# A change to a kernel

A Trainium2 kernel in raw Bass. Each change is traced through the code before it is run; then its result is given, and at the end why.

## The inputs

From the reference program:

~~~python
D_MODEL = 1024
BATCH = 1
SEQ = 1024
DEPTH = 1
CHUNK = 64
HEAD_DIM = 64
EPS = 1e-6
ROPE_THETA = 10000.0
A_HEADS = 4
A_LEFT_CHUNKS = 8
A_BAND = (A_LEFT_CHUNKS + 1) * CHUNK
REL_CLIP = 128
B_HEADS = 4
IDX_HEADS = 4
IDX_DIM = 64
TOPK_MAX = 256
Q_BLOCK = 128
C_WIDTH = 512
C_BLOCKS = 8
C_BLOCK_DIM = C_WIDTH // C_BLOCKS
C_CONV = 4
LRU_C = 8.0
N_BRANCH = 3
A_WIDTH = A_HEADS * HEAD_DIM
B_WIDTH = B_HEADS * HEAD_DIM
MIX_WIDTH = A_WIDTH + B_WIDTH + C_WIDTH
D_FF = -(-8 * D_MODEL // (3 * 256)) * 256
IN_SPLITS = (A_WIDTH, A_WIDTH, A_WIDTH,
             B_WIDTH, B_WIDTH, B_WIDTH,
             IDX_HEADS * IDX_DIM, IDX_DIM, IDX_HEADS,
             C_WIDTH, C_WIDTH,
             N_BRANCH * D_MODEL)
D_IN = sum(IN_SPLITS)
DEPTH_2 = 2
GRID_W = 64
CTX_LEN = 256
NEG = -1e30
ROPE_DIM = 64
A_HEADS_2 = 8
A_KV_HEADS = 2
A_HEAD_DIM = ROPE_DIM
A_WINDOW = 128
B_HEAD_DIM = ROPE_DIM
C_HEADS = 4
C_Q_RANK = 256
C_KV_RANK = 128
C_NOPE_DIM = 128
C_ROPE_DIM = ROPE_DIM
def setup_inputs(seed=0):
    out = dict(first_inputs(seed))
    for name, value in second_inputs(seed + 1).items():
        if name != "x":
            out[name + "_2"] = value
    return out
def setup_inputs(seed=0):
    import zlib
    import numpy as np
    out = dict(_drawn_inputs(seed))
    spreads = {}
    factors = {'g_mix': 4.74,
     'qk_gain_a': 8.0,
     'rel_bias': 8.0,
     'qk_gain_b': 8.0,
     'g_idx_k': 8.0,
     'conv_b': 2.806,
     'lru_ba': 8.0,
     'lru_bx': 8.0,
     'b_gate': 8.0,
     'g_ffn': 3.933,
     'ev_norm_g_2': 8.0,
     'ev_b_ada_2': 3.501,
     'ev_a_sink_2': 8.0,
     'ev_b_lambda_2': 8.0,
     'ev_b_subln_g_2': 8.0,
     'od_norm_g_2': 8.0,
     'od_b_ada_2': 5.267,
     'od_c_q_norm_g_2': 8.0,
     'od_c_kv_norm_g_2': 8.0,
     'od_d_rpb_2': 64.0,
     'final_norm_g_2': 9.018}
    for name, (base, spread) in spreads.items():
        noise = np.random.default_rng([zlib.crc32(name.encode()), seed]).standard_normal(out[name].shape)
        drawn = base * np.exp(spread * noise) if base else spread * noise
        out[name] = jnp.asarray(drawn.astype(out[name].dtype))
    for name, factor in factors.items():
        out[name] = (out[name] * factor).astype(out[name].dtype)
    return out
~~~

## The kernel

This version passes the check below. Parts that the changes do not touch are left out, as marked.

~~~python
import numpy as np
import concourse.bass as bass
from concourse import mybir
F = mybir.dt.float32
R = mybir.dt.float32r
ACT = mybir.ActivationFunctionType
ALU = mybir.AluOpType
AX = mybir.AxisListType
P = 128
T = 1024
TC = 1280
EPS = 1e-6
NEG = -1e30
OUT_OF_RANGE = -3.0e38
TAKEN = -3.3e38
FFN_GROUPS = [4, 4, 4, 4, 3, 3]
CH1 = [(0, 512), (512, 512)]
CH2 = [(0, 512), (512, 512), (1024, 256)]
def weight_tiles():
    tiles = [("iq0", 8, 128), ("iq1", 8, 128), ("ikw", 8, 68)]
    for j in range(4):
        tiles += [(f"cx{j}", 8, 128), (f"cy{j}", 8, 128)]
# ... lines 23 to 63 left out
def weight_offsets():
    at, out = 0, {}
    for name, kt, m in weight_tiles():
        out[name] = (at, kt, m)
        at += P * kt * m
    return out, at
VECS = [("g_mix", 8), ("aq_g", 1), ("ak_g", 1), ("bq_g", 1), ("bk_g", 1), ("ik_g", 1), ("conv_w", 16),
# ... lines 71 to 73 left out
CONSTS = [("ident", 128), ("o1024", 128), ("o64", 128), ("o256", 128), ("o128", 128), ("swap32", 128),
          ("swap16", 128), ("win", 384), ("col", 64)]
def offsets(table):
    at, out = 0, {}
    for name, n in table:
        out[name] = (at, n)
        at += n
    return out, at
class Tok:
    def __init__(self, sem, value=None):
        self.sem, self.value, self.wanted = sem, value, False
class Slot:
    def __init__(self, sem):
        self.sem, self.count = sem, 0
class Queue:
    def __init__(self, sem):
        self.sem, self.items, self.last = sem, [], None
    def wait(self, *toks):
        for t in toks:
            if isinstance(t, (list, tuple)):
                self.wait(*t)
            elif t is not None:
                t.wanted = True
                self.items.append((None, t))
    def op(self, fn, *waits):
        self.wait(*waits)
        t = Tok(self.sem)
        self.items.append((fn, t))
        self.last = t
        return t
    def dma(self, out, in_, slot, *waits):
        self.wait(*waits)
        slot.count += 16
        t = Tok(slot.sem, slot.count)
        self.items.append((lambda e: e.dma_start(out, in_), t))
        return t
    def number(self):
        n = 0
        for fn, t in self.items:
            if fn is not None and t.sem is self.sem and t.wanted:
                n += 1
                t.value = n
# ... lines 116 to 129 left out
    def __init__(self, nc):
        self.nc, self.at, self.n, self.marks = nc, (nc.sbuf_base + 63) // 64 * 64, 0, []
    def __call__(self, shape, dt=F):
        size = 4
        for s in shape[1:]:
            size *= s
        t = self.nc.alloc_sbuf_tensor_at(f"m{self.n}", list(shape), dt, offset=self.at)
        self.n += 1
        self.at += (size + 63) // 64 * 64
        assert self.at <= self.nc.sbuf_usable_end, (self.at, self.nc.sbuf_usable_end)
        return t
    def __enter__(self):
        self.marks.append(self.at)
        return self
    def __exit__(self, *a):
        self.at = self.marks.pop()
    def over(self, at):
        self.marks.append(self.at)
        self.at = at
        return _Over(self)
class _Over:
    def __init__(self, mem):
        self.mem = mem
    def __enter__(self):
        return self.mem
    def __exit__(self, *a):
        self.mem.at = self.mem.marks.pop()
def build(nc, w, vec_d, cst_d, tab_d, xT, ctxT, biasA, biasD, lruw, out):
    W_AT, _ = weight_offsets()
    V_AT, NVEC = offsets(VECS)
    C_AT, NCST = offsets(CONSTS)
    sems = {}
    def sem(name):
        sems[name] = nc.alloc_semaphore(name)
        return sems[name]
    PE, A, V, G, SP = (Queue(sem(f"s_{n}")) for n in ("pe", "act", "dve", "pool", "sp"))
# ... lines 166 to 169 left out
    PS = nc.alloc_psum_tensor("PS", [P, 4096], F)
    x1_d = nc.dram_tensor("x1_scratch", [8, P, T], F, kind="Internal").ap()
    y_d = nc.dram_tensor("y_scratch", [8, P, TC], F, kind="Internal").ap()
    g_d = nc.dram_tensor("g_scratch", [24, P, T], F, kind="Internal").ap()
    def move(out_ap, in_ap, *waits, q=None):
        q = q or G
        pool = free_slots if q is G else hw_slots
        s = pool[0]
        pool.append(pool.pop(0))
        if s.count:
            q.wait(Tok(s.sem, s.count))
        t = q.dma(out_ap, in_ap, s, *waits)
        pending.append(t)
        return t
    def barrier():
        lasts = [q.last for q in (PE, A, V, G) if q.last is not None]
        for q in (PE, A, V, G):
            q.wait(*[t for t in lasts if t is not q.last], *pending)
        pending.clear()
    bank_free = [[] for _ in range(8)]
    turn, fill_turn = [0], [0]
    def bank(b):
        return PS[:, 512 * b:512 * b + 512]
    def take(first=0, n=6):
        b = first + turn[0] % n
        turn[0] += 1
        PE.wait(*bank_free[b])
        return b
    def fill_bank(banks):
        if not banks:
            return take()
        b = banks[fill_turn[0] % len(banks)]
        fill_turn[0] += 1
        PE.wait(*bank_free[b])
        return b
    h_at = mem.at
    Hh = mem([P, 8, TC], R)
    Hl = mem([P, 8, TC], R)
    NRAW, NSPL = 2, 2
# ... lines 209 to 214 left out
    tabs = mem([P, 2, T])
# ... lines 216 to 219 left out
    nsink = mem([P, 8])
    def vc(name, i=0, n=1):
        a = V_AT[name][0] + i
        return vec[:, a:a + n]
    def cc(name, r=P, n=None):
        a, m = C_AT[name]
        return cst[0:r, a:a + (n or m)]
# ... lines 227 to 233 left out
    def w_load(upto):
        while st["load"] < min(upto, len(order)):
            i = st["load"]
            name, kt, m = order[i]
            s = i % NRAW
            at = W_AT[name][0]
            loaded[i] = SP.dma(raw[s][:, 0:kt * m],
                               w[at:at + P * kt * m].rearrange("(p c) -> p c", p=P), raw_slot[s], *raw_free[s])
            st["load"] += 1
# ... lines 243 to 260 left out
        _, kt, m = order[i]
# ... lines 262 to 266 left out
            def release(tok):
                raw_free[r] = [tok]
            return (lambda k: raw[r][:, k * m:(k + 1) * m]), kt, release
        s, toks = parts[i]
        PE.wait(*toks)
        def release(tok):
            spl_free[s] = [tok]
        return (lambda k: (whi[s][:, k * m:(k + 1) * m], wlo[s][:, k * m:(k + 1) * m])), kt, release
    def mm3(o, L, Rr, start, stop):
        PE.op(lambda e: e.matmul(o, L[0], Rr[0], start=start, stop=False))
        PE.op(lambda e: e.matmul(o, L[0], Rr[1], start=False, stop=False))
        return PE.op(lambda e: e.matmul(o, L[1], Rr[0], start=False, stop=stop))
    def mm(o, L, Rr, start=True, stop=True):
        return PE.op(lambda e: e.matmul(o, L, Rr, start=start, stop=stop))
    def linear_steps(name, rhs, chunks, evac, rows=P, banks=None):
        get, kt, release = w_get(name)
        for n, (t0, tn) in enumerate(chunks):
            b = fill_bank(banks)
            o = bank(b)[0:rows, 0:tn]
            for k in range(kt):
                tok = mm3(o, get(k), rhs(k, t0, tn), k == 0, k == kt - 1)
                if k == kt - 1:
                    bank_free[b] = evac(o, t0, tn, tok)
                    if n == len(chunks) - 1:
                        release(tok)
                yield
    def linear(*args, **kw):
        for _ in linear_steps(*args, **kw):
            pass
    class Fill:
        def __init__(self, jobs, steps):
            self.jobs, self.left, self.done = jobs, steps, 0
        def pull(self, n):
            for _ in range(n):
                if next(self.jobs, self) is self:
                    self.left = 0
                    return
                self.left, self.done = max(0, self.left - 1), self.done + 1
        def drain(self):
            for _ in self.jobs:
                pass
            self.left = 0
    h_ready = {}
    def h_rhs(k, t0, tn):
        PE.wait(*h_ready.get((k, t0), []))
        return Hh[:, k, t0:t0 + tn], Hl[:, k, t0:t0 + tn]
    def act(out_, in_, f, *waits, **kw):
        return A.op(lambda e: e.activation(out_, in_, f, **kw), *waits)
    def split(hi, lo, src, *waits):
        t1 = A.op(lambda e: e.copy(hi, src), *waits)
        t2 = V.op(lambda e: e.tensor_tensor(lo, src, hi.bitcast(F), ALU.subtract), *waits, t1)
        return [t1, t2]
    def tt(out_, a, b, op, *waits, q=None):
        return (q or V).op(lambda e: e.tensor_tensor(out_, a, b, op), *waits)
    def ts(out_, a, s1, s2, o0, o1, *waits):
        if s2 is None:
            return V.op(lambda e: e.tensor_scalar(out_, a, s1, None, o0), *waits)
        return V.op(lambda e: e.tensor_scalar(out_, a, s1, s2, o0, o1), *waits)
    def stt(out_, a, s, b, o0, o1, *waits, q=None):
        return (q or V).op(lambda e: e.scalar_tensor_tensor(out=out_, in0=a, scalar=s, in1=b, op0=o0, op1=o1), *waits)
    def root(rs, ps, tok):
        n = rs.shape[0]
        t = act(rs, ps, ACT.Sqrt, tok, bias=epst[0:n, 0:1])
        return V.op(lambda e: e.reciprocal(rs, rs), t), t
    class Squares:
        def __init__(self, rs, sq):
            self.rs, self.sq = rs, sq
            self.free, self.n, self.t = [[] for _ in sq], 0, {}
        def add(self, c, x, tn, *waits):
            r = self.rs[c][:, 0:tn]
            if c not in self.t:
                self.t[c] = act(r, x, ACT.Square, *waits)
                return
            i = self.n % len(self.sq)
            self.n += 1
            q = self.sq[i][:, 0:tn]
            t = act(q, x, ACT.Square, *waits, self.free[i])
            self.t[c] = tt(r, r, q, ALU.add, self.t[c], t)
            self.free[i] = [self.t[c]]
    def norm_bufs(ns, nr, nt, pieces=None):
        pieces = pieces or [mem([P, 512]) for _ in range(ns + nr + nt)]
        return pieces[0:ns], pieces[ns:ns + nr], pieces[ns + nr:ns + nr + nt]
    def norm_split(src, kt, ones, chunks, g, shift, ready, hi, lo, bufs, sums=None):
        sq, rs, tmp = bufs
        if sums is None:
# ... lines 352 to 356 left out
        for c, (t0, tn) in enumerate(chunks):
# ... lines 358 to 362 left out
        for c, (t0, tn) in enumerate(chunks):
# ... lines 364 to 368 left out
        for c, (t0, tn) in enumerate(chunks):
# ... lines 370 to 392 left out
    with mem:
        mem([P, 7872])
        low_end = mem.at
        X = mem([P, 8, T])
        bufs = [norm_bufs(2, 1, 3) for _ in CH1]
# ... lines 398 to 404 left out
    for q in (PE, A, V, G):
        q.wait(*t_c, t_e)
    def copy_to(dst, scale=1.0):
        toks = []
        def evac(o, t0, tn, tok):
            d = dst(t0, tn)
            if scale == 1.0:
                t = A.op(lambda e: e.copy(d, o), tok)
            else:
                t = A.op(lambda e: e.mul(d, o, scale), tok)
            toks.append(t)
            return [t]
        evac.toks = toks
        return evac
    def post(items, bufs, between=None, after=()):
        work = [(it, t0, tn) for it in items for t0, tn in it[2]]
        out_t, old = [], list(after)
        deep = len(bufs) // 2
        for w0 in range(0, len(work), deep):
# ... lines 424 to 429 left out
            normed = [c for c in batch if c["gain"] is not None]
            for c in normed:
                t = act(c["x"], c["z"], ACT.Square, *c["t"], *old)
                PE.wait(t)
                c["b"] = take()
                c["o"] = bank(c["b"])[0:c["rows"], 0:c["tn"]]
                c["m"] = mm(c["o"], cc("o64", c["rows"], c["rows"]), c["x"])
            if normed and between:
                between()
            for c in normed:
                t, ta = root(c["x"], c["o"], c["m"])
                bank_free[c["b"]] = [ta]
                c["t"] = [stt(c["z"], c["z"], c["gain"][0:c["rows"], :], c["x"], ALU.mult, ALU.mult, t, *c["t"])]
            for c in batch:
                if c["swap"]:
                    PE.wait(*c["t"])
                    b = take()
                    o = bank(b)[0:c["rows"], 0:c["tn"]]
                    m = mm(o, cc(c["swap"], c["rows"], c["rows"]), c["z"])
                    cos, sin = (tabs[0:c["rows"], i, c["t0"]:c["t0"] + c["tn"]] for i in range(2))
                    tg = tt(c["x"], c["z"], cos, ALU.mult, *c["t"], *old, q=G)
                    tv = tt(c["y"], o, sin, ALU.mult, m, *old)
                    bank_free[b] = [tv]
                    c["t"] = [tg, tv, m]
            if between:
                between()
            last = []
            for c in batch:
                if c["swap"]:
                    c["t"] = [tt(c["z"], c["x"], c["y"], ALU.add, *c["t"])]
                last += split(c["hi"], c["lo"], c["z"], *c["t"])
            old = last
            out_t += last
        return out_t
    def to_token_major(z, tiles, parts_, z_toks):
        out_t = []
        for _ in token_major_steps(z, tiles, parts_, z_toks, None, out_t):
            pass
        return out_t
    def token_major_steps(z, tiles, parts_, z_toks, banks, out_t):
        PE.wait(*z_toks)
        for k0 in range(0, tiles, 4):
            n = min(4, tiles - k0)
            b = fill_bank(banks)
            for i in range(n):
                o = PS[:, 512 * b + 128 * i:512 * b + 128 * i + 128]
                src = z[:, (k0 + i) * 128:(k0 + i) * 128 + 128]
                m = PE.op(lambda e, o=o, src=src: e.transpose(o, src, ident))
            o = PS[:, 512 * b:512 * b + 128 * n].rearrange("p (a c) -> p a c", c=128)
            t_h = [act(vh[:, k0:k0 + n, c0:c0 + fn], o[:, :, f0:f0 + fn], ACT.Copy, m)
                   for vh, _, c0, f0, fn in parts_]
            bank_free[b] = [tt(vl[:, k0:k0 + n, c0:c0 + fn], o[:, :, f0:f0 + fn],
                               vh[:, k0:k0 + n, c0:c0 + fn].bitcast(F), ALU.subtract, *t_h)
                            for vh, vl, c0, f0, fn in parts_]
            out_t += bank_free[b]
            yield
    def post_steps(items, bufs, banks, done):
        n, free = 0, [[] for _ in bufs]
        for z, chunks, gain, swap, toks in items:
            for t0, tn in chunks:
                i = n % len(bufs)
                n += 1
                zc, x, t = z[:, t0:t0 + tn], bufs[i][:, 0:tn], list(toks)
                if gain is not None:
                    t1 = act(x, zc, ACT.Square, *t, free[i])
                    yield
                    PE.wait(t1)
                    b = fill_bank(banks)
                    o = bank(b)[:, 0:tn]
                    m = mm(o, cc("o64"), x)
                    t1, ta = root(x, o, m)
                    bank_free[b] = [ta]
                    t = free[i] = [stt(zc, zc, gain, x, ALU.mult, ALU.mult, t1, *t)]
                    yield
                if swap and t0 < T:
                    PE.wait(*t)
                    b = fill_bank(banks)
                    o = bank(b)[:, 0:tn]
                    m = mm(o, cc(swap), zc)
                    cos, sin = (tabs[:, a, t0:t0 + tn] for a in range(2))
                    tg = tt(zc, zc, cos, ALU.mult, m, *t, q=G)
                    tv = tt(x, o, sin, ALU.mult, m, free[i])
                    bank_free[b] = [tv]
                    t = free[i] = [tt(zc, zc, x, ALU.add, tg, tv)]
                    yield
                done += t
    class Attention:
        def __init__(self, s_banks, pt_banks, o_banks, fill_banks, width, npt=2, second=0):
            self.s_at = [512 * b[0] for b in s_banks]
            self.s_banks, self.pt_banks, self.o_banks, self.fill_banks = s_banks, pt_banks, o_banks, fill_banks
            self.E = [mem([P, width]) for _ in range(4 + second)]
            self.second = second
            self.S = [mem([P, 8]) for _ in range(4 + second)]
            self.pth = [mem([P, 512], R) for _ in range(npt)]
            self.ptl = [mem([P, 512], R) for _ in range(npt)]
            self.npt = npt
            ne = len(self.E)
            self.e_free = [[] for _ in range(ne)]
            self.e_unread = [False] * ne
            self.pt_free = [[] for _ in range(self.npt)]
            self.ns = self.nb = self.nr = self.np = 0
            self.n_e = [0, 0]
        def start(self):
            self.s_free = [[t for b in banks for t in bank_free[b]] for banks in self.s_banks]
            self.todo, self.behind = [], None
        def qk(self, f):
            s = f["s"] = self.ns % len(self.s_at)
            self.ns += 1
            out_ = []
            for c0, cn, terms in f["chunks"]:
                at = self.s_at[s] + c0
                while cn:
                    m = min(cn, 512 - at % 512)
# ... lines 543 to 547 left out
        def soft1(self, f):
# ... lines 549 to 551 left out
            while self.e_unread[e]:
                self.step()
            f["e"], free = e, self.e_free[e]
            E, S = self.E[e], self.S[e]
            f["E"], f["S"] = E, S
            f["pad_t"] = []
            for c in f.get("pads", ()):
                pad = E[:, c:c + 128]
                f["pad_t"].append(G.op(lambda e_: e_.memset(pad, 0.0), *free))
            V.wait(f["tok"], free)
            scale, pieces = f.get("scale", 1.0), f["pieces"]
            base = self.s_at[f["s"]]
            mt, f["exp"] = [], []
            for a, (c0, n, e0, bias) in enumerate(pieces):
                src, d = PS[:, base + c0:base + c0 + n], E[:, e0:e0 + n]
                if bias is None:
                    neg = len(pieces) == 1 and scale == 1.0
                    o = S[:, 0:1] if neg else S[:, 1 + a:2 + a]
                    mt.append(self.reduce(o, src, neg))
# ... lines 571 to 582 left out
        def reduce(self, o, src, neg):
            return V.op(lambda e: e.tensor_reduce(o, src, AX.X, ALU.max, negate=neg))
        def biased(self, d, src, bias, o):
            return V.op(lambda e: e.tensor_tensor_reduce(d, src, bias, 1.0, OUT_OF_RANGE, ALU.add, ALU.max, o))
        def soft2(self, f):
            S, scale = f["S"], f.get("scale", 1.0)
            A.wait(f["nm_t"], self.e_free[f["e"]])
            et = []
            for d, src, a in f["exp"]:
                et.append(act(d, src, ACT.Exp, bias=S[:, 0:1], scale=scale, accum_out=S[:, 3 + a:4 + a]))
            self.s_free[f["s"]] = [f["mt"][-1], et[-1]]
            if "sink" in f:
                et.append(act(S[:, 5:6], vc("sink", f["sink"]), ACT.Exp, bias=S[:, 0:1]))
            f["et"] = et
        def soft3(self, f):
            S, E = f["S"], f["E"]
# ... lines 599 to 628 left out
        def queue(self, u):
# ... lines 630 to 636 left out
            O = PS[:, 512 * ob:512 * ob + 256]
            st_ = {}
            def turn_over(g):
# ... lines 640 to 642 left out
                self.nb += 1
                PE.wait(*bank_free[b])
                i = 0
                for e0, _, _ in groups[g]:
# ... lines 647 to 659 left out
            def multiply(g):
                r, (hi_t, lo_t) = st_[g]
                PE.wait(hi_t)
                if g == 0:
                    PE.wait(*bank_free[ob])
                last = g == len(groups) - 1
                for i, (_, vh, vl) in enumerate(groups[g]):
# ... lines 667 to 676 left out
            def step_of(g):
                def fn():
                    turn_over(g)
                    if self.behind:
                        self.behind()
                    self.behind = lambda: multiply(g)
                return fn
            self.todo += [step_of(g) for g in range(len(groups))]
        def turn(self, o, s):
            return PE.op(lambda e: e.transpose(o, s, ident))
        def step(self):
            self.todo.pop(0)()
# ... lines 689 to 752 left out
        def finish(self, late):
            u, f = late
            self.soft3(f)
            if f is u["fronts"][-1]:
                while self.todo:
                    self.step()
                self.queue(u)
    class Keys:
        def __init__(self, hi, lo, p0, p1, a):
            self.hi, self.lo, self.p0, self.p1, self.a = hi, lo, p0, p1, a
        def __call__(self, n):
            return self.hi[self.p0:self.p1, self.a:self.a + n], self.lo[self.p0:self.p1, self.a:self.a + n]
        def after(self, n):
            return Keys(self.hi, self.lo, self.p0, self.p1, self.a + n)
    def pair(hi, lo, p0, p1, a, n):
        return hi[p0:p1, a:a + n], lo[p0:p1, a:a + n]
    def s_start(n):
        return 128 if n % 512 == 128 and n > 512 else 0
    def y_store(j, yt, n, *waits):
        return move(y_d[j][:, 0:n], yt[:, 0:n], *waits)
    for c, (t0, tn) in enumerate(CH1):
# ... lines 774 to 788 left out
    with mem:
        score = [mem([P, 128 * (b + 1)]) for b in range(8)]
        with mem:
# ... lines 792 to 824 left out
            for b in range(2, 8):
                n = 128 * (b + 1)
                sc = score[b]
                for h in range(4):
# ... lines 829 to 831 left out
                    for x_ in banks:
                        PE.wait(*bank_free[x_])
                    for c0 in range(0, n, 512):
                        cn = min(512, n - c0)
# ... lines 836 to 850 left out
        with mem:
# ... lines 852 to 890 left out
            for b in (6, 7):
                PE.wait(*bank_free[b])
            m_order = [(kind, m_) for kind in ("od",) for m_ in range(24)]
            def modulate(n):
                for kind, m_ in m_order[:n]:
                    get, kt, release = w_get(f"{kind[0]}a{m_}")
                    for k in range(8):
                        m = mm(PS[:, 512 * m_bank[kind] + 2 * m_:512 * m_bank[kind] + 2 * m_ + 2], get(k),
                               csil[:, 2 * k:2 * k + 2], k == 0, k == 7)
                    release(m)
                del m_order[:n]
                return m
            e_slot, e_load, e_done = [Slot(sem(f"s_e{i}")) for i in range(6)], [], []
            def e_fetch(upto):
                while len(e_load) < min(upto, 24):
                    n = len(e_load)
                    at_ = W_AT[f"ea{n}"][0]
                    e_load.append(SP.dma(ring[n % 6][:, :], w[at_:at_ + P * 1024].rearrange("(p c) -> p c", p=P),
                                         e_slot[n % 6], *e_done[n - 6:n - 5] if n >= 6 else []))
            def modulate_first(n):
                PE.wait(e_load[n])
                for k in range(8):
                    m = mm(PS[:, 512 * m_bank["ev"] + 2 * n:512 * m_bank["ev"] + 2 * n + 2],
                           ring[n % 6][:, 128 * k:128 * k + 128], csil[:, 2 * k:2 * k + 2], k == 0, k == 7)
                e_done.append(m)
                e_fetch(n + 6)
# ... lines 917 to 922 left out
                    def ev_s(o, t0, tn, tok):
                        g_t.append(act(gd[:, t0:t0 + tn], o, ACT.Sigmoid, tok, gf, bias=vc("b_gate", 8 * i + d)))
                        return [g_t[-1]]
# ... lines 926 to 941 left out
            t = ts(sa[:, :], sa[:, :], 0.0, None, ALU.max, None, t)
            t = stt(sd_[:, :], sd_[:, :], 2.0, sa[:, :], ALU.mult, ALU.add, t)
            t = ts(c8[:, :], sd_[:, :], -8.0, None, ALU.mult, None, t)
            t_s = [ts(nc8[:, :], sd_[:, :], 8.0, None, ALU.mult, None, t), t]
# ... lines 946 to 950 left out
            for c in range(4):
                s = c
                tg = act(gl[c][:, :], gl[c][:, :], ACT.Gelu_apprx_tanh, gl_t[c])
                A.wait(prev_scan)
                t = ts(u[:, :], xc[s][:, 0:T], vc("conv_w", c), vc("conv_b", c), ALU.mult, ALU.add, *xc_t[c], prev_scan)
                for j in range(1, 4):
                    t = stt(u[:, :], xc[s][:, j:j + T], vc("conv_w", 4 * j + c), u[:, :], ALU.mult, ALU.add, t)
                m_t = modulate(6)
                PE.wait(t, t_l)
                for w_i, (dst, bn) in enumerate(((r, "lru_ba"), (i_, "lru_bx"))):
                    for t0, tn in CH1:
                        b = take()
                        m = mm(bank(b), lw[:, c, w_i, :], u[:, t0:t0 + tn])
                        ts_ = act(dst[:, t0:t0 + tn], bank(b), ACT.Sigmoid, m, bias=vc(bn, c))
                        bank_free[b] = [ts_]
                ta = act(a_[:, :], r[:, :], ACT.Exp, ts_, scale=c8[:, c:c + 1])
                tth = act(th[:, :], r[:, :], ACT.Tanh, scale=nc8[:, c:c + 1])
                t = tt(i_[:, :], i_[:, :], u[:, :], ALU.mult, ts_)
                t1 = tt(r[:, :], a_[:, :], a_[:, :], ALU.mult, ta, tth)
                t1 = stt(r[:, :], r[:, :], 1.0, th[:, :], ALU.add, ALU.mult, t1, tth)
                t2 = act(r[:, :], r[:, :], ACT.Sqrt, t1)
                t = tt(i_[:, :], i_[:, :], r[:, :], ALU.mult, t, t2)
                t = V.op(lambda e: e.tensor_tensor_scan(th[:, :], a_[:, :], i_[:, :], 0.0, ALU.mult, ALU.add), t, ta)
                t = tt(yc[:, :], th[:, :], gl[s][:, :], ALU.mult, t, tg, t_y)
                prev_scan = t
                t_y = y_store(4 + c, yc, T, t)
            st["lo"] = V
            for kind in ("ev", "od"):
                b, (mod, gs) = m_bank[kind], mods[kind]
                o = PS[:, 512 * b:512 * b + 48].rearrange("p (a c) -> p a c", c=2)
                bb = vc(f"{kind}_b", 0, 24).rearrange("p (a c) -> p a c", c=1).to_broadcast([P, 24, 2])
                t = tt(mod[:, :, :], o, bb, ALU.add, m_t)
                bank_free[b] = [t]
                for s in range(2):
                    stt(gs[:, :, s], mod[:, 8:16, s], 1.0, vc(f"{kind}_g", 0, 8), ALU.add, ALU.mult, t)
            barrier()
        with mem:
            zq, zk, zv = (mem([P, T]) for _ in range(3))
            yt = zv
            qh, ql, kh, kl = (mem([P, T], R) for _ in range(4))
            vh, vl = mem([P, 8, 128], R), mem([P, 8, 128], R)
            g2 = {kind: mem([P, 1]) for kind in "ab"}
            bias = mem([P, 2, 640])
            at = Attention([[0, 1], [2, 3]], [4, 5], [6], [7], T)
            bufs = [x[:, a:a + 512] for x in at.E for a in (0, 512)]
            pieces = [mem([P, 512]) for _ in range(2)]
            t_g = {kind: ts(g2[kind][:, :], vc(f"{kind}q_g"), 0.125, None, ALU.mult, None) for kind in "ab"}
            ev = {}
            def qk_jobs(kind, j, banks):
                for s, z in (("q", zq), ("k", zk)):
                    e_ = copy_to(lambda t0, tn: z[:, t0:t0 + tn])
                    yield from linear_steps(f"{kind}{s}{j}", h_rhs, CH1, e_, banks=banks)
                    ev[s] = e_.toks
            order_ab = [("a", 0), ("a", 1), ("b", 0), ("b", 1)]
            for _ in qk_jobs("a", 0, None):
                pass
            t_y = None
            bias_t = [move(bias[:, :, :], biasA[:, 0:2, :])]
            ready = []
            for n_ab, (kind, j) in enumerate(order_ab):
                if kind == "a":
                    V.wait(*bias_t)
                    for i in range(2):
                        for d in (bias[0:64, i, 576:640], bias[64:128, i, 0:64]):
                            t = V.op(lambda e, d=d: e.memset(d, NEG))
                    V.wait(t)
                nxt = order_ab[n_ab + 1:n_ab + 2]
                done = []
                def value_steps(banks):
                    A.wait(t_y)
                    e_ = copy_to(lambda t0, tn: zv[:, t0:t0 + tn])
                    yield from linear_steps(f"{kind}v{j}", h_rhs, CH1, e_, banks=banks)
                    ev["v"] = e_.toks
                def steps():
                    if n_ab:
                        yield from value_steps(at.fill_banks)
                        yield from token_major_steps(zv, 8, [(vh, vl, 0, 0, 128)], ev["v"], at.fill_banks, [])
                    for k_, j_ in nxt:
                        yield from qk_jobs(k_, j_, at.fill_banks)
                        sw = "swap32" if k_ == "b" else None
                        yield from post_steps([(zk, CH1, vc(f"{k_}k_g"), sw, ev["k"]),
                                               (zq, CH1, g2[k_][:, :], sw, ev["q"] + [t_g[k_]])],
                                              pieces, at.fill_banks, done)
                def tail(tok):
                    if nxt == [("a", 1)]:
                        bias_t[:] = [move(bias[:, :, :], biasA[:, 2:4, :], V.last)]
                    if nxt:
                        ready[:] = split(kh[:, :], kl[:, :], zk[:, :], *done, tok)
                        ready.extend(split(qh[:, :], ql[:, :], zq[:, :], *done, tok))
                if n_ab == 0:
                    v_fill = Fill(value_steps(None), 16)
                    ready += post([(zq, P, CH1, g2[kind], None, qh, ql, ev["q"] + [t_g[kind]]),
                                   (zk, P, CH1, vc(f"{kind}k_g"), None, kh, kl, ev["k"])], bufs,
                                  lambda: v_fill.pull(8))
                    v_fill.drain()
                    ready += to_token_major(zv, 8, [(vh, vl, 0, 0, 128)], ev["v"])
                    barrier()
                units = []
                for b0 in range(0, 8, 2):
                    lo = max(0, b0 - 4) if kind == "a" else 0
                    tiles = range(lo, b0 + 2)
                    for i in range(2):
                        rows = slice(64 * i, 64 * i + 64)
                        fronts = []
                        for b in (b0, b0 + 1):
                            first = max(0, b - 4) if kind == "a" else 0
                            n = 128 * (b + 1 - first)
                            bi = bias[:, i, 640 - n:640] if kind == "a" else score[b][:, :]
                            q = pair(qh, ql, 64 * i, 64 * i + 64, 128 * b, 128)
                            s0 = s_start(n)
                            fronts.append({
                                "pieces": [(s0, n, 128 * (first - lo), bi)],
                                "chunks": [(s0, n, [(q, Keys(kh, kl, 64 * i, 64 * i + 64, 128 * first))])],
                                "pads": [128 * (y - lo) for y in tiles if not first <= y <= b]})
                        yd = yt[rows, 128 * b0:128 * b0 + 256]
                        units.append({"fronts": fronts,
                                      "keys": [(128 * (y - lo), vh[:, y, :], vl[:, y, :]) for y in tiles],
                                      "evac": lambda o, m, yd=yd, rows=rows: [act(yd, o[rows, :], ACT.Copy, m)]})
                more = (12 if nxt and nxt[0][0] == "b" else 8) + 32 if nxt else 0
                at.run(units, ready, Fill(steps(), more + (18 if n_ab else 0)), 18 if n_ab else 0, tail)
                t_y = y_store((0 if kind == "a" else 2) + j, yt, T, A.last)
            barrier()
    with mem:
        Yh, Yl = mem([P, 8, T], R), mem([P, 8, T], R)
        t_tab = move(tabs[:, :, :], tab_d[1].rearrange("a p t -> p a t"))
        gate = [mem([P, T]) for _ in range(5)]
        mg = mem([P, 512])
        t1b = mem([P, 512])
        g_free = [[] for _ in range(5)]
        y_ready = []
        for k in range(8):
            t_d = move(gate[k % 5][:, :], y_d[k][:, 0:T], *g_free[k % 5])
            g_free[k % 5] = split(Yh[:, k, :], Yl[:, k, :], gate[k % 5][:, :], t_d)
            y_ready += g_free[k % 5]
        PE.wait(*y_ready)
        sig, t_m = [], []
        for d in range(8):
            get, kt, release = w_get(f"wb{d}")
            for c, (t0, tn) in enumerate(CH1):
                last = None
                for i, (k0, k1) in enumerate(((0, 2), (2, 4), (4, 8))):
                    b = take()
                    for k in range(k0, k1):
                        m = mm3(bank(b), get(k), (Yh[:, k, t0:t0 + tn], Yl[:, k, t0:t0 + tn]), k == k0, k == k1 - 1)
                    n = 3 * d + i
                    while len(sig) < min(n + 3, 24):
                        x = len(sig)
                        sig.append(move(gate[(x + 3) % 5][:, :], g_d[8 * (x % 3) + x // 3], *g_free[(x + 3) % 5]))
                    if i == 0:
                        last = tt(mg[:, :], bank(b), gate[(n + 3) % 5][:, t0:t0 + tn], ALU.mult, m, sig[n], *t_m)
                        bank_free[b] = [last]
                    else:
                        t = tt(t1b[:, :], bank(b), gate[(n + 3) % 5][:, t0:t0 + tn], ALU.mult, m, sig[n], last)
                        bank_free[b] = [t]
                        last = tt(mg[:, :], mg[:, :], t1b[:, :], ALU.add, t, last)
                    g_free[(n + 3) % 5] = [last]
# ... lines 1107 to 1109 left out
    def load_split(src_d, n):
        with mem:
            s = [mem([P, TC]) for _ in range(3)]
            fr = [[], [], []]
            for k in range(8):
                t_d = move(s[k % 3][:, 0:n], src_d[k][:, 0:n], *fr[k % 3])
                fr[k % 3] = split(Hh[:, k, 0:n], Hl[:, k, 0:n], s[k % 3][:, 0:n], t_d)
        return [t for f in fr for t in f]
    with mem:
        X = mem([P, 8, TC])
        GM = max(FFN_GROUPS)
        uh, ul = mem([P, GM, T], R), mem([P, GM, T], R)
        sg = [mem([P, 512]) for _ in range(2)]
        bufs = norm_bufs(1, 3, 2)
        t_x = [move(X[:, :, 0:T], xT.rearrange("k p t -> p k t")),
               move(X[:, :, T:TC], ctxT.rearrange("k p t -> p k t"))]
        V.wait(*t_x)
        def add_to(d, sums=None):
            def evac(o, t0, tn, tok):
                x = X[:, d, t0:t0 + tn]
                t = tt(x, x, o, ALU.add, tok)
                if sums:
                    sums.add(t0 // 512, x, tn, t)
                return [t]
            return evac
        def x_at(k, t0, tn):
            return X[:, k, t0:t0 + tn]
        def hh_at(k, t0, tn):
            return Hh[:, k, t0:t0 + tn]
        def hl_at(k, t0, tn):
            return Hl[:, k, t0:t0 + tn]
# ... lines 1141 to 1153 left out
                def ev_g(o, t0, tn, tok):
                    c = t0 // 512
                    sil[c] = act(sg[c][:, :], o, ACT.Silu, tok, sg_free[c])
                    return [sil[c]]
                def ev_u(o, t0, tn, tok):
                    c = t0 // 512
                    t = tt(sg[c][:, :], sg[c][:, :], o, ALU.mult, tok, sil[c])
                    sg_free[c] = split(uh[:, f, t0:t0 + tn], ul[:, f, t0:t0 + tn], sg[c][:, :], t)
                    return [t]
# ... lines 1163 to 1174 left out
        def cond_of(c):
            return 1 if c == 2 else 0
        def modulated(kind, bufs, sums):
            m_, g_ = mods[kind]
            return norm_split(x_at, 8, cc("o1024"), CH2, lambda k, c: g_[:, k, cond_of(c):cond_of(c) + 1],
                              lambda k, c: m_[:, k, cond_of(c):cond_of(c) + 1], [], hh_at, hl_at, bufs, sums)
# ... lines 1181 to 1183 left out
    def gate_evac(gt, n=TC):
        toks = []
        def evac(o, t0, tn, tok):
            toks.append(act(gt[:, t0:t0 + tn], o, ACT.Silu, tok))
            return [toks[-1]]
        evac.toks = toks
        return evac
    def plain(yt, rows, b0, free):
        yd = yt[rows, 128 * b0:128 * b0 + 256]
        return lambda o, m: [act(yd, o[rows, :], ACT.Copy, m, *free)]
    def gated(yt, gt, rows, b0):
        yd, gd = yt[rows, 128 * b0:128 * b0 + 256], gt[rows, 128 * b0:128 * b0 + 256]
        return lambda o, m: [tt(yd, o[rows, :], gd, ALU.mult, m)]
    with mem:
# ... lines 1198 to 1200 left out
        zq, zk, zv, zg, yt = (mem([P, TC]) for _ in range(5))
        qh, ql, kh, kl = (mem([P, TC], R) for _ in range(4))
        pieces = [zg[:, 0:512], zg[:, 512:1024]]
        ev = {}
        def next_steps(chunks, nxt, banks):
            for s, z, scale in (("q", zq, 0.125), ("k", zk, 1.0), ("v", zv, 1.0)):
                if s in nxt:
                    e_ = copy_to(lambda t0, tn: z[:, t0:t0 + tn], scale)
                    yield from linear_steps(nxt[s], h_rhs, chunks[s], e_, banks=banks)
                    ev[s] = e_.toks
        def rotate_steps(nxt, banks, done):
            yield from post_steps([(z, CH2, None, "swap16", ev[s]) for s, z in (("k", zk), ("q", zq)) if s in nxt],
                                  pieces, banks, done)
        def gate_steps(name, chunks, free, banks):
            A.wait(*free)
            e_ = copy_to(lambda t0, tn: zg[:, t0:t0 + tn])
            yield from linear_steps(name, h_rhs, chunks, e_, banks=banks)
        def parts_of(nxt, *waits):
            toks = split(kh[:, :], kl[:, :], zk[:, :], *waits) if "k" in nxt else []
            return toks + split(qh[:, :], ql[:, :], zq[:, :], *waits)
        CHE = {s: CH2 for s in "qkv"}
        for _ in next_steps(CHE, {"q": "eq0", "k": "ek0", "v": "ev"}, None):
# ... lines 1223 to 1225 left out
        done = []
        for _ in rotate_steps("qk", None, done):
# ... lines 1228 to 1240 left out
                def steps():
                    if j == 0:
                        yield from token_major_steps(zv, 10, [(vh[i], vl[i], c, 64 * i, 64) for i in range(2)
                                                              for c in (0, 64)], ev["v"], at.fill_banks, [])
                    yield from next_steps(CHE, nxt, at.fill_banks)
                    yield from rotate_steps(nxt, at.fill_banks, done)
                def tail(tok):
                    ready[:] = parts_of(nxt, *done, tok)
# ... lines 1249 to 1275 left out
        with mem.over(inner_at):
# ... lines 1277 to 1280 left out
            t_g8 = ts(g8[:, :], vc("subln"), 1.0 - (0.8 - 0.6), None, ALU.mult, None)
            def finish_steps(h, free, banks):
                t_s = act(zg[:, :], zg[:, :], ACT.Silu, A.last)
                for t0, tn in CH2:
# ... lines 1285 to 1300 left out
                def steps():
                    if h:
                        yield from finish_steps(h - 1, ready, at.fill_banks)
                    yield from token_major_steps(zv, 10, [(vh, vl, 0, 0, 128)], ev["v"], at.fill_banks, [])
                    yield from next_steps(CHE, nxt, at.fill_banks)
                    yield from rotate_steps(nxt, at.fill_banks, done)
                def tail(tok):
                    if h < 3:
                        ready[:] = parts_of("qk", *done, tok)
# ... lines 1310 to 1331 left out
    with mem:
        X = mem([P, 8, TC])
        PE.wait(*load_split(y_d, TC))
        mem([P, 9216])
        bufs = norm_bufs(1, 3, 2)
# ... lines 1337 to 1339 left out
        def add_gated(d, sums=None):
            def evac(o, t0, tn, tok):
                s, x = 1 if t0 >= T else 0, X[:, d, t0:t0 + tn]
                t = stt(x, o, mod[:, 16 + d, s:s + 1], x, ALU.mult, ALU.add, tok)
                if sums:
                    sums.add(t0 // 512, x, tn, t)
                return [t]
            return evac
# ... lines 1348 to 1355 left out
    with mem:
# ... lines 1357 to 1359 left out
        at = Attention([[0, 1], [2, 3]], [4, 5], [6], [7], T)
        zq, zk, zv, zg, yt = mem([P, T]), mem([P, TC]), mem([P, TC]), mem([P, T]), mem([P, T])
        qh, ql = mem([P, T], R), mem([P, T], R)
        kh, kl = mem([P, TC], R), mem([P, TC], R)
        CHO = {"q": CH1, "k": CH2, "v": CH2}
        for _ in next_steps(CHO, {s: f"d{s}0" for s in "qkv"}, None):
# ... lines 1366 to 1368 left out
        START = {0: (0, 7), 1: (0, 5), 6: (8, 3), 7: (8, 1)}
        def bias_load(j, *free):
            toks = []
            for i in range(2):
                t = move(bt[i][:, :, :], biasD[2 * j + i], *free)
                cm = cc("col").rearrange("p (a c) -> p a c", a=1).to_broadcast([P, 14, 64])
                toks.append(tt(bt[i][:, :, :], bt[i][:, :, :], cm, ALU.add, t, q=G))
            return toks
        def bias_inner(toks):
            V.wait(*toks)
            for i in range(2):
                t = V.op(lambda e, i=i: e.tensor_copy(bi[i][:, :], bt[i][:, 2:12, :].rearrange("p a c -> p (a c)")))
                for rows, c0, c1 in (((0, 64), 512, 640), ((64, 128), 0, 64), ((64, 128), 576, 640)):
                    t = V.op(lambda e, i=i, rows=rows, c0=c0, c1=c1: e.memset(bi[i][rows[0]:rows[1], c0:c1], NEG), t)
# ... lines 1383 to 1388 left out
            def steps():
                yield from token_major_steps(zv, 10, [(vh, vl, 0, 0, 128)], ev["v"], at.fill_banks, [])
                yield from next_steps(CHO, nxt, at.fill_banks)
            def hook():
                if j < 3:
                    bias_t[:] = bias_load(j + 1, V.last)
            def tail(tok):
                if j < 3:
                    ready[:] = parts_of("qk", *ev["q"], *ev["k"], tok)
                    bias_inner(bias_t)
# ... lines 1399 to 1415 left out
                            "pieces": [(s0, n, 128 * (first - tiles[0]), bias), (s0 + n, 256, 768, None)],
# ... lines 1417 to 1428 left out
    SC = 192.0 ** -0.5
# ... lines 1430 to 1471 left out
            def q_rhs(k, t0, tn):
                return cqh[:, k, t0:t0 + tn], cql[:, k, t0:t0 + tn]
            def kv_rhs(k, t0, tn):
                return ckh[:, t0:t0 + tn], ckl[:, t0:t0 + tn]
            def ev_split(hi, lo):
                toks = []
                def evac(o, t0, tn, tok):
                    t = split(hi[:, t0:t0 + tn], lo[:, t0:t0 + tn], o, tok)
                    toks.extend(t)
                    return t
                evac.toks = toks
                return evac
# ... lines 1484 to 1511 left out
    with mem:
        X = mem([P, 8, T])
# ... lines 1514 to 1520 left out
        sq = [mem([P, 512]) for _ in range(2)]
        rs = [mem([P, 512]) for _ in range(2)]
        n, sq_free, sums = 0, [[], []], []
        for c, (t0, tn) in enumerate(CH1):
# ... lines 1525 to 1554 left out
        def _(e):
            PE.emit(e)
        @block.scalar
        def _(e):
            A.emit(e)
        @block.vector
        def _(e):
            V.emit(e)
        @block.gpsimd
        def _(e):
            G.emit(e)
        @block.sync
        def _(e):
            SP.emit(e)
def columns(v):
    return np.ascontiguousarray(np.asarray(v).reshape(-1, P).T)
def constants():
# ... lines 1572 to 1595 left out
    tabs = []
    for a, sign in ((ang1, np.where(d % 64 < 32, -1.0, 1.0)), (ang2, np.where(d % 32 < 16, -1.0, 1.0))):
        a = a.astype(np.float64)
        tabs.append([np.tile(np.cos(a).T, (2, 1)), np.tile((np.sin(a) * sign[None, :]).T, (2, 1))])
    return cst, np.array(tabs).astype(f)
def layout(inp):
# ... lines 1602 to 1605 left out
    ev = np.split(i["ev_w_in_2"][0], np.cumsum([512, 128, 128, 512, 512, 512]), axis=1)
# ... lines 1607 to 1610 left out
    DFF = fo.shape[0]
    parts = {}
    def cols(a, j):
        return a[:, 128 * j:128 * j + 128]
# ... lines 1615 to 1617 left out
        k_ = ev[1][:, 64 * j:64 * j + 64]
# ... lines 1619 to 1648 left out
    at, total = weight_offsets()
# ... lines 1650 to 1652 left out
    def two(v):
        return np.concatenate([v, v])[:, None]
# ... lines 1655 to 1669 left out
    cst, tabs = constants()
# ... lines 1671 to 1684 left out
def kernel(**inputs):
# ... lines 1686 to 1690 left out
    for name, a in arrays.items():
        feed[f"in_{name}"] = np.ascontiguousarray(a)
        args.append(nc.dram_tensor(f"in_{name}", a.shape, F, kind="ExternalInput").ap())
    out = nc.dram_tensor("out_0", (8, P, T), F, kind="ExternalOutput").ap()
# ... lines 1695 to 1699 left out
~~~

## The check

Each version is built for the chip and then run in the instruction-level simulator with its race detector on. The run must end, and the outputs must be finite and agree with the reference within bounds. A version can fail by a data race, a semaphore race, a deadlock, NaN or inf, wrong values, a read of memory that it has not written, or a refusal by the build. The simulator fills memory that was never written with NaN and refuses most reads of bytes that still belong to an earlier tile.

## Change 1, to the kernel above

~~~diff
--- before.py
+++ after.py
@@ -484,35 +484,46 @@
             out_t += bank_free[b]
             yield
     def post_steps(items, bufs, banks, done):
-        n, free = 0, [[] for _ in bufs]
-        for z, chunks, gain, swap, toks in items:
-            for t0, tn in chunks:
-                i = n % len(bufs)
-                n += 1
-                zc, x, t = z[:, t0:t0 + tn], bufs[i][:, 0:tn], list(toks)
-                if gain is not None:
-                    t1 = act(x, zc, ACT.Square, *t, free[i])
+        free = [[] for _ in bufs]
+        work = [(it, t0, tn) for it in items for t0, tn in it[1]]
+        for w0 in range(0, len(work), len(bufs)):
+            batch = []
+            for i, ((z, _, gain, swap, toks), t0, tn) in enumerate(work[w0:w0 + len(bufs)]):
+                batch.append({"i": i, "z": z[:, t0:t0 + tn], "x": bufs[i][:, 0:tn], "t": list(toks), "t0": t0,
+                              "tn": tn, "gain": gain, "swap": swap if t0 < T else None})
+            normed = [c for c in batch if c["gain"] is not None]
+            for c in normed:
+                c["sq"] = act(c["x"], c["z"], ACT.Square, *c["t"], free[c["i"]])
+                yield
+            for c in normed:
+                PE.wait(c["sq"])
+                b = fill_bank(banks)
+                o = bank(b)[:, 0:c["tn"]]
+                m = mm(o, cc("o64"), c["x"])
+                t, ta = root(c["x"], o, m)
+                bank_free[b] = [ta]
+                c["t"] = free[c["i"]] = [stt(c["z"], c["z"], c["gain"], c["x"], ALU.mult, ALU.mult, t, *c["t"])]
+                yield
+                yield
+            for c in batch:
+                if c["swap"]:
+                    PE.wait(*c["t"])
+                    b = fill_bank(banks)
+                    o = bank(b)[:, 0:c["tn"]]
+                    m = mm(o, cc(c["swap"]), c["z"])
+                    cos, sin = (tabs[:, a, c["t0"]:c["t0"] + c["tn"]] for a in range(2))
+                    tg = tt(c["z"], c["z"], cos, ALU.mult, m, *c["t"], q=G)
+                    tv = tt(c["x"], o, sin, ALU.mult, m, free[c["i"]])
+                    bank_free[b] = [tv]
+                    c["t"] = free[c["i"]] = [tt(c["z"], c["z"], c["x"], ALU.add, tg, tv)]
                     yield
-                    PE.wait(t1)
-                    b = fill_bank(banks)
-                    o = bank(b)[:, 0:tn]
-                    m = mm(o, cc("o64"), x)
-                    t1, ta = root(x, o, m)
-                    bank_free[b] = [ta]
-                    t = free[i] = [stt(zc, zc, gain, x, ALU.mult, ALU.mult, t1, *t)]
-                    yield
-                if swap and t0 < T:
-                    PE.wait(*t)
-                    b = fill_bank(banks)
-                    o = bank(b)[:, 0:tn]
-                    m = mm(o, cc(swap), zc)
-                    cos, sin = (tabs[:, a, t0:t0 + tn] for a in range(2))
-                    tg = tt(zc, zc, cos, ALU.mult, m, *t, q=G)
-                    tv = tt(x, o, sin, ALU.mult, m, free[i])
-                    bank_free[b] = [tv]
-                    t = free[i] = [tt(zc, zc, x, ALU.add, tg, tv)]
-                    yield
-                done += t
+                done += c["t"]
+    def weave(main, side, every):
+        for n, _ in enumerate(main):
+            yield
+            if n % every == every - 1:
+                next(side, None)
+        yield from side
     class Attention:
         def __init__(self, s_banks, pt_banks, o_banks, fill_banks, width, npt=2, second=0):
             self.s_at = [512 * b[0] for b in s_banks]
@@ -996,14 +1007,14 @@
             pieces = [mem([P, 512]) for _ in range(2)]
             t_g = {kind: ts(g2[kind][:, :], vc(f"{kind}q_g"), 0.125, None, ALU.mult, None) for kind in "ab"}
             ev = {}
-            def qk_jobs(kind, j, banks):
-                for s, z in (("q", zq), ("k", zk)):
-                    e_ = copy_to(lambda t0, tn: z[:, t0:t0 + tn])
-                    yield from linear_steps(f"{kind}{s}{j}", h_rhs, CH1, e_, banks=banks)
-                    ev[s] = e_.toks
+            def qk_job(s, z, kind, j, banks):
+                e_ = copy_to(lambda t0, tn: z[:, t0:t0 + tn])
+                yield from linear_steps(f"{kind}{s}{j}", h_rhs, CH1, e_, banks=banks)
+                ev[s] = e_.toks
             order_ab = [("a", 0), ("a", 1), ("b", 0), ("b", 1)]
-            for _ in qk_jobs("a", 0, None):
-                pass
+            for s, z in (("q", zq), ("k", zk)):
+                for _ in qk_job(s, z, "a", 0, None):
+                    pass
             t_y = None
             bias_t = [move(bias[:, :, :], biasA[:, 0:2, :])]
             ready = []
@@ -1026,11 +1037,12 @@
                         yield from value_steps(at.fill_banks)
                         yield from token_major_steps(zv, 8, [(vh, vl, 0, 0, 128)], ev["v"], at.fill_banks, [])
                     for k_, j_ in nxt:
-                        yield from qk_jobs(k_, j_, at.fill_banks)
                         sw = "swap32" if k_ == "b" else None
-                        yield from post_steps([(zk, CH1, vc(f"{k_}k_g"), sw, ev["k"]),
-                                               (zq, CH1, g2[k_][:, :], sw, ev["q"] + [t_g[k_]])],
-                                              pieces, at.fill_banks, done)
+                        yield from qk_job("q", zq, k_, j_, at.fill_banks)
+                        yield from weave(qk_job("k", zk, k_, j_, at.fill_banks),
+                                         post_steps([(zq, CH1, g2[k_][:, :], sw, ev["q"] + [t_g[k_]])],
+                                                    pieces, at.pt_banks, done), 2)
+                        yield from post_steps([(zk, CH1, vc(f"{k_}k_g"), sw, ev["k"] + done)], pieces, at.pt_banks, done)
                 def tail(tok):
                     if nxt == [("a", 1)]:
                         bias_t[:] = [move(bias[:, :, :], biasA[:, 2:4, :], V.last)]
@@ -1066,7 +1078,7 @@
                         units.append({"fronts": fronts,
                                       "keys": [(128 * (y - lo), vh[:, y, :], vl[:, y, :]) for y in tiles],
                                       "evac": lambda o, m, yd=yd, rows=rows: [act(yd, o[rows, :], ACT.Copy, m)]})
-                more = (12 if nxt and nxt[0][0] == "b" else 8) + 32 if nxt else 0
+                more = (8 if nxt and nxt[0][0] == "b" else 6) + 32 if nxt else 0
                 at.run(units, ready, Fill(steps(), more + (18 if n_ab else 0)), 18 if n_ab else 0, tail)
                 t_y = y_store((0 if kind == "a" else 2) + j, yt, T, A.last)
             barrier()
~~~

### Trace

1. Hunks in order.
   - `post_steps`: now takes work in batches of `len(bufs)`. All Squares come first, then all normalisations (two yields each), then all rotations. `done +=` moves to the end of each batch. It touches `bufs`, `z` in place and `bank_free`.
   - `weave` is new: it interleaves two generators.
   - `qk_jobs` becomes `qk_job(s, z, ...)`, and the first call is now a plain loop over q and k.
   - `steps()`: q projection, then k projection woven with the q post-processing, then the k post-processing. Both post-processings now use `at.pt_banks` = [4, 5] instead of bank 7.
   - `more`: 12/8 becomes 8/6, plus 32.

2. `post_steps` in a/b, one item of two chunks (0,512), (512,512) and two buffers. There is one batch: i=0 gets chunk 0 and i=1 gets chunk 1. The two Squares write different pieces. Chunk 0: PE waits `c["sq"]`, and `mm` into bank b reads x. `root` issues Sqrt over x after m and a reciprocal after Sqrt; `stt` waits the reciprocal. The Sqrt overwrite of x follows the matmul's read through `tok`. The `stt` overwrite of z follows the Square's read through Square → mm → Sqrt → reciprocal. No link rests on queue order.

3. Rotation for kind b. PE waits `c["t"]` (the `stt`), then m reads z. `tg` on GpSimd writes z in place, after m and the `stt`. `tv` writes x, after m and `free[c["i"]]`, the `stt` that read x. The final add waits `tg, tv`. GpSimd's operands are `z` and `tabs`, both SBUF; the PSUM operand goes to VectorE in `tv`. That matters because the Trainium skill's PSUM page gives GpSimd no PSUM access. Every operand here has a legal home.

4. Are any closures bound late inside the batch loops? `act`, `mm`, `tt`, `stt` and `root` capture their own parameters, and the `cos, sin` generator is unpacked at once. Reassigning `b`, `o` and `c` cannot alter queued instructions.

5. Other user: `rotate_steps` with CH2, items k and q, gain None. The batches are (k0,k512), (k1024,q0), (q512,q1024). Buffer index i equals the old n % 2 throughout. Chunk 1024 has swap None, so its `c["t"]` is `list(toks)` and `done` receives it, as the tail needs. For q0 the buffer is i=1, whose `free[1]` is the k512 add; `tv` waits it. In the third batch q512 uses i=0, with `free[0]` from k0. `banks=None` goes to `take()`, which waits `bank_free`. Buffer reuse across batches is ordered by `free`, kept outside the batch loop.

6. Reuse across calls: the zk `post_steps` builds a fresh `free` of empty lists while `pieces` were just used for zq. Does its first Square overwrite x too soon? Its toks are `ev["k"] + done`. That list is built after `weave` returns, and `weave` ends with `yield from side`. So `done` holds both zq chunks' final tokens: for a the `stt` that read x, for b the add that read x. Earlier PE reads and ACT writes of x come before those by step 2. The addition makes a new list, so later growth of `done` is harmless. Closed by `ev["k"] + done`.

7. `weave` counts. The main side has 16 yields (2 chunks × 8 k). The side advances after n = 1, 3, ..., 15, eight times. Kind a: 2 + 4 = 6 yields; the seventh `next` finishes it and adds to `done`; the eighth returns the default None. Kind b: 6 + 2 = 8 yields; the eighth stops on the last one, and `yield from side` runs the trailing `done +=`. `enumerate` exhausts main, so `ev["k"]` is set before it is read. `ev["q"]` is set by `qk_job("q", ...)` before the side's arguments are evaluated.

8. `more`: q 16, k 16, k post 6 or 8, leftover 0, so 38 or 40. The code gives 6 + 32 and 8 + 32. With values, 16 + 2 token-major steps = 18, unchanged. The budget matches the generator.

9. Interleaving inside an accumulation. `linear_steps` holds bank 7 open while the side issues start=True matmuls. By the skill's PSUM page, `first_mm` clears bits of only its own 2 KiB bank. The side writes bank 4 or 5, and a [128, 512] fp32 output is exactly one bank. The partial sum in bank 7 survives. Had the side stayed on bank 7, its start would have cleared the open group; the diff's `at.pt_banks` avoids that.

10. Sharing banks 4 and 5 with the probability transposes. `fill_bank` picks `banks[fill_turn[0] % 2]` and issues `PE.wait(*bank_free[b])`. `turn_over` also shows `PE.wait(*bank_free[b])`, so each side waits the other's last recorded reader. The post side records `[ta]` (Sqrt, sole reader of o) or `[tv]` (sole reader), with no yield between bank choice and record. The recording lines and bank pick in `turn_over` are left out, as is where `run` pulls. The printed `step_of` calls `turn_over` as a plain function, and `multiply` waits `hi_t` on SBUF pieces. Nothing printed leaves bank 4 or 5 unrecorded across a pull. `start` snapshots only `s_banks` 0 to 3, so no stale copy exists for 4 and 5.

11. Could the added waits form a cycle? `op` creates a token only as its item is appended, and every new wait names a token already made. Generation order is therefore a valid execution order for all queues, the extra PE waits on ACT and VectorE included. Slots and semaphores gain nothing new.

12. z buffers. The woven k projection writes `zk` on ACT while post works on `zq`; these are disjoint. The q projection still precedes k, after `ready` from the previous tail. The tail's `split` waits `*done`, holding all four chunks' tokens. `w_get` is called for k at the first woven step; its body is left out, but the post work takes no weight slot.

13. Names: `s, z` now loop in `build` itself. `qk_job`'s lambda captures the parameter z, and the queued lambdas printed at build level read neither name late. `qk_jobs` has no remaining caller in the printed lines.

14. Weighing: no fault follows from the printed code. The riskiest new access is the PE write of a norm or rotation product into bank 4 or 5 between transposes, closed by `PE.wait(*bank_free[b])` on both sides. The remaining doubt is in the unprinted middle of `turn_over` and `run`. The arithmetic per element is unchanged, so the expected result is a pass.

Verdict before the run: it passes the check (chance of passing: 88 in 100).

### Result

The version passed the check.

## Why change 1 passed

A near version failed with a data race:

~~~text
RaceCondition: Single-core race (core 0)
WRITE(m108_157) without proper synchronization with prior op READ(m108_157) which is DVE instruction #777, but this WRITE is only synchronized with DVE instructions through #775.
Prior Instruction I-27277 : DVE TensorTensor wait:S[s_dve]>=724 out=[dt.float32@m84_133_set:[[1024, 128], [1, 512]]] in=[dt.float32@m84_133_set:[[1024, 128], [1, 512]], dt.float32@m108_157_set:[[512, 128], [1, 512]]] op=AluOpType.add  update:S[s_dve]++1
[cut]
~~~

From that version to this one:

~~~diff
--- before.py
+++ after.py
@@ -1043,5 +1043,5 @@
                                          post_steps([(zq, CH1, g2[k_][:, :], sw, ev["q"] + [t_g[k_]])],
                                                     pieces, at.pt_banks, done), 2)
-                        yield from post_steps([(zk, CH1, vc(f"{k_}k_g"), sw, ev["k"])], pieces, at.pt_banks, done)
+                        yield from post_steps([(zk, CH1, vc(f"{k_}k_g"), sw, ev["k"] + done)], pieces, at.pt_banks, done)
                 def tail(tok):
                     if nxt == [("a", 1)]:
~~~

The easiest place to break is the hand-over of `pieces` between two calls. The kernel before the change processed zk and zq in one `post_steps` call, so one `free` list ordered each Square into `x` after the previous reader. The change makes two calls, and the second starts with `free = [[] for _ in bufs]`. Its first Square into each piece is then held only by its toks. `ev["k"]` holds only the ACT copies of the k projection, which do not wait for the zq rotation's last add reading the piece.

The line `ev["k"] + done` closes this. `weave` ends with `yield from side`, so `done` already holds both zq chunks' final tokens. Each comes after the last read of its piece: the `stt` for kind a, the add for kind b.

The near version differs only in lacking `+ done`. Its message shows a DVE add as the prior reader of m108_157, the second operand beside a buffer of row step 1024. That fits `tt(c["z"], c["z"], c["x"], ALU.add, tg, tv)` for kind b, with m108_157 likely a piece. The write is synchronised with DVE only through #775, and the read is #777. The writing instruction is cut from the message; it is likely the zk Square. The rule comes from the message: a write into a piece must be synchronised with a prior read of the same piece.

The trace in hindsight. The forecast was right. Step 6 decided it: it asked whether the second call's empty `free` lets a Square overwrite a piece early, and closed that with `ev["k"] + done` and the end of `weave`. Step 7 supports it with the count of eight side advances against 6 or 8 side yields. Step 10 rested on the left-out middle of `turn_over` and on `run` for the sharing of banks 4 and 5; step 12 rested on the left-out `w_get`, and on `run` for what orders the zq overwrite after the previous tail's split. The result settles those doubts for the simulator only; a chip run is not run.

To carry over. When one call that tracks scratch buffer readers in a local list is split into two calls over the same buffers, check that the second call's first write waits for the first call's last readers, and that their tokens are already in the list when its arguments are evaluated.
